# A change to a kernel

A Trainium2 kernel in raw Bass. Each change is traced through the code before it is run; then its result is given, and at the end why.

## The inputs

From the reference program:

~~~python
D_MODEL = 1024
BATCH = 1
SEQ = 512
DEPTH = 2
EXPAND = 2
D_INNER = EXPAND * D_MODEL
HEAD_DIM = 64
ROPE_THETA = 500000.0
ROPE_DIM = HEAD_DIM // 4
BLOCK = 128
EPS = 1e-6
DA_WIDTH = D_INNER // 2
DA_VDIM = 2 * HEAD_DIM
DA_HEADS = DA_WIDTH // DA_VDIM
HG_WIDTH = D_INNER - DA_WIDTH
HG_EXPAND = 128
HG_HEADS = HG_WIDTH // HG_EXPAND
HG_CHUNK = 64
SW_HEADS = D_INNER // HEAD_DIM
SW_KV_HEADS = SW_HEADS // 8
SW_WINDOW = 128
N_EVEN = (DEPTH + 1) // 2
N_ODD = DEPTH // 2
EVEN_SIZES = (DA_WIDTH, DA_WIDTH, DA_WIDTH, DA_WIDTH,
              HG_WIDTH, HG_WIDTH, HG_WIDTH, HG_WIDTH, HG_WIDTH)
ODD_SIZES = (D_INNER, SW_KV_HEADS * HEAD_DIM, SW_KV_HEADS * HEAD_DIM, D_INNER)
EVEN_IN = sum(EVEN_SIZES)
ODD_IN = sum(ODD_SIZES)
kernel_name = "hybrid_diffattn_hgrn2_swa_encoder"
_drawn_inputs = setup_inputs
def setup_inputs(seed: int = 0) -> dict:
    key = jax.random.key(seed)
    ks = jax.random.split(key, 16)
    f32 = jnp.float32
    nrm = lambda k, shp, sc: jax.random.normal(k, shp, f32) * sc
    return {
        "x": nrm(ks[0], (BATCH, SEQ, D_MODEL), 1.0),
        "norm_even": 1.0 + nrm(ks[1], (N_EVEN, D_MODEL), 0.02),
        "w_in_even": nrm(ks[2], (N_EVEN, D_MODEL, EVEN_IN), D_MODEL ** -0.5),
        "lambda_qk": nrm(ks[3], (N_EVEN, 4, HEAD_DIM), 0.1),
        "subln_w": 1.0 + nrm(ks[4], (N_EVEN, DA_VDIM), 0.02),
        "hgrn_norm_w": 1.0 + nrm(ks[5], (N_EVEN, HG_EXPAND), 0.02),
        "hgrn_lb_logits": nrm(ks[6], (2, N_EVEN, HG_WIDTH), 0.5),
        "w_out_even": nrm(ks[7], (N_EVEN, D_INNER, D_MODEL), D_INNER ** -0.5),
        "norm_odd": 1.0 + nrm(ks[8], (N_ODD, D_MODEL), 0.02),
        "w_in_odd": nrm(ks[9], (N_ODD, D_MODEL, ODD_IN), D_MODEL ** -0.5),
        "sink_logits": nrm(ks[10], (N_ODD, SW_HEADS), 0.5),
        "w_out_odd": nrm(ks[11], (N_ODD, D_INNER, D_MODEL), D_INNER ** -0.5),
        "final_norm": 1.0 + nrm(ks[12], (D_MODEL,), 0.02),
    }
def setup_inputs(seed=0):
    import zlib
    import numpy as np
    out = dict(_drawn_inputs(seed))
    spreads = {}
    factors = {'norm_even': 3.165,
     'lambda_qk': 8.0,
     'subln_w': 8.0,
     'hgrn_norm_w': 6.455,
     'norm_odd': 8.0,
     'sink_logits': 8.0,
     'final_norm': 2.893}
    for name, (base, spread) in spreads.items():
        noise = np.random.default_rng([zlib.crc32(name.encode()), seed]).standard_normal(out[name].shape)
        drawn = base * np.exp(spread * noise) if base else spread * noise
        out[name] = __import__('jax').numpy.asarray(drawn.astype(out[name].dtype))
    for name, factor in factors.items():
        out[name] = (out[name] * factor).astype(out[name].dtype)
    return out
~~~

## The kernel

This version passes the check below. Parts that the changes do not touch are left out, as marked.

~~~python
from contextlib import ExitStack
import numpy as np
import concourse.bass as bass
from concourse import mybir
ALU = mybir.AluOpType
ACT = mybir.ActivationFunctionType
AX_X = mybir.AxisListType.X
F32 = mybir.dt.float32
F32R = mybir.dt.float32r
BF16 = mybir.dt.bfloat16
U8 = mybir.dt.uint8
P = 128
SEQ = 512
DM = 1024
KT = DM // P
DI = 2 * DM
HD = 64
ROPE = HD // 4
NC = SEQ // P
HEADS = 8
# ... lines 21 to 25 left out
SCALE = HD ** -0.5
LAM_INIT = 0.8 - 0.6 * 1.0
EPS = 1e-6
MASKED = -1e30
EXP_LOG = "natural_log_exp_and_others"
DMA = 16
SWAP = list(range(ROPE // 2, ROPE)) + list(range(ROPE // 2)) + list(range(ROPE, 32))
class Count:
    def __init__(self, sem, per=0, lead=0, unit=1):
        self.sem, self.per, self.lead, self.unit = sem, per, lead, unit
    def at(self, h, n):
        return self.unit * (self.lead + self.per * h + n)
    def due(self, h, n):
        return not isinstance(self.at(h, n), int) or self.at(h, n) > 0
# ... lines 40 to 44 left out
        self.full = Count(ctx.enter_context(nc.semaphore(f"{name}_full")), per, lead)
        self.free = Count(ctx.enter_context(nc.semaphore(f"{name}_free")), per, lead)
# ... lines 47 to 51 left out
    return pe.matmul(out, lo, moving_hi, start=False, stop=stop)
class Root:
    def __init__(self, nc, ctx, name, xT, ones, eps, squares, rstd):
        sem = lambda s: Count(ctx.enter_context(nc.semaphore(f"{name}_{s}")))
# ... lines 56 to 63 left out
    def add(self, dve, k):
# ... lines 65 to 78 left out
        act.activation(self.rstd, self.rstd, ACT.Exp, scale=-0.5).then_inc(self.rooted.sem, 1)
class Unscaled:
    def __init__(self, nc, ctx, name, xT, w, hH, hL):
        sem = lambda s: Count(ctx.enter_context(nc.semaphore(f"{name}_{s}")))
# ... lines 83 to 113 left out
def even_layer(nc, w_raw, w_hi, w_lo, wn, rstd, xT, eye, ones, rope, eps, x, w_in, w_out, norm, lam, subln, hgw,
               rope_d, levels_d, eye_d, w_in_next, norm_next, over):
    with ExitStack() as ctx:
        sb = lambda name, shape, dt=F32: ctx.enter_context(nc.sbuf_tensor(name, shape, dt))
        sem = lambda name, *a, **k: Count(ctx.enter_context(nc.semaphore(name)), *a, **k)
# ... lines 119 to 126 left out
        probs = sb("probs", [P, 2, SEQ])
# ... lines 128 to 132 left out
        small = sb("small", [P, 64])
        gf, gb = sb("gf", [P, NC, LP]), sb("gb", [P, NC, LP])
        lf = sb("lf", [P, SEQ])
        keys = sb("keys", [P, 2, SEQ])
        query = sb("query", [P, SEQ])
# ... lines 138 to 148 left out
        row_max, neg_max = small[:, 0:8], small[:, 8:16]
        row_sum, weight = small[:, 16:24], small[:, 24:32]
# ... lines 151 to 159 left out
        S = [Bank(nc, ctx, "score0", 10, 0), Bank(nc, ctx, "score1", 9, 0)]
        O, W = Bank(nc, ctx, "out", 6, -4), Bank(nc, ctx, "wide", 4, -3)
        T = Bank(nc, ctx, "turn", 8, 0)
# ... lines 163 to 165 left out
        landed = sem("constants_landed", unit=DMA)
# ... lines 167 to 170 left out
        ready = sem("constants_ready")
# ... lines 172 to 181 left out
        peak, neg_peak = sem("row_max", 8), sem("neg_row_max", 4)
# ... lines 183 to 238 left out
        def _(sp):
            sp.dma_start(eye[:], eye_d).then_inc(x_landed[0].sem, DMA)
            sp.dma_start(wn[:, 0], norm).then_inc(norm_landed.sem, DMA)
            def load_x(i):
                for a in range(2):
                    part = x[2 * a * P:2 * (a + 1) * P, i * SEQ:(i + 1) * SEQ].rearrange("(t p) d -> p t d", p=P)
# ... lines 245 to 330 left out
        def _(pe):
# ... lines 332 to 579 left out
        def _(act):
# ... lines 581 to 642 left out
            def key(h, d):
                act.wait_ge(log_key.sem, log_key.at(h, d + 1))
                act.activation(soft[:, d], keys[:, d], ACT.Exp).then_inc(key_exp.sem, 1)
            def soft_max(h, t):
                act.wait_ge(neg_peak.sem, neg_peak.at(h, t + 1))
                if mixing.due(h, 4 * t):
                    act.wait_ge(mixing.sem, mixing.at(h, 4 * t))
                for c in range(2):
                    i = 2 * t + c
                    act.activation(probs[:, c], S[c][:], ACT.Exp, bias=neg_max[:, i:i + 1], scale=SCALE,
                                   accum_out=row_sum[:, i:i + 1]).then_inc(S[c].free.sem, 1)
            def weigh_second(h, t):
                act.wait_ge(mixing.sem, mixing.at(h, 4 * t + 2))
                act.activation(probs[:, 1], probs[:, 1], ACT.Copy,
                               scale=weight[:, 2 * t + 1:2 * t + 2]).then_inc(mixing.sem, 1)
# ... lines 658 to 671 left out
            def far_decays(h):
# ... lines 673 to 675 left out
                act.activation(total[:, 0], gf[:, :, P], ACT.Exp).then_inc(far_exp.sem, 1)
                act.activation(total[:, 1], gb[:, :, P], ACT.Exp).then_inc(far_exp.sem, 1)
                act.wait_ge(key_both.sem, key_both.at(h, 1))
                act.activation(chunked(soft[:, 0, 0:3 * P]), gf[:, 1:NC, 1:LP], ACT.Exp).then_inc(far_exp.sem, 1)
                act.wait_ge(far_diff.sem, far_diff.at(h, 2))
                act.activation(decay[:, 1, 0:3 * P], decay[:, 1, 0:3 * P], ACT.Exp).then_inc(far_exp.sem, 1)
                if S[0].full.due(h, 0):
                    act.wait_ge(S[0].full.sem, S[0].full.at(h, 0))
                act.activation(scaled[:, 0, 1, 0:3 * P], decay[:, 0, 0:3 * P], ACT.Exp).then_inc(far_exp.sem, 1)
                act.wait_ge(shifted.sem, shifted.at(h, 2))
                act.activation(scaled[:, 1, 1, 0:3 * P], keys[:, 1, P:4 * P], ACT.Exp).then_inc(far_exp.sem, 1)
# ... lines 687 to 698 left out
            def near_decays(h, i):
# ... lines 700 to 704 left out
                act.activation(scaled[:, i % 2], buf(i)[:, :, :], ACT.Exp).then_inc(near_exp.sem, 1)
# ... lines 706 to 723 left out
            for t, into in enumerate((decay, soft, turned, probs)):
                for i in range(2):
                    act.wait_ge(x_landed[i].sem, x_landed[i].at(0, 2 if i else 3))
                act.activation(into[:, :, :].rearrange("p a t -> p (a t)"), x_tiles[t // 2][:, t % 2, :], ACT.Square,
                               accum_out=x_squares[:, t:t + 1]).then_inc(rms.squared.sem, 1)
# ... lines 729 to 732 left out
            act.activation(lam_e, lam_e, ACT.Exp).then_inc(lam_steps.sem, 1)
# ... lines 734 to 847 left out
        def _(dve):
            dve.sem_inc(O.free.sem, 1)
            dve.sem_inc(W.free.sem, 1)
            for at, value in ((ones, 1.0), (eps, EPS), (gf[:, :, 0:1], 0.0), (gb[:, :, 0:1], 0.0)):
                dve.memset(at, value).then_inc(ready.sem, 1)
            dve.wait_ge(ready.sem, ready.at(0, 1))
            dve.tensor_copy(ones_r[:], ones).then_inc(ready.sem, 1)
# ... lines 855 to 857 left out
            def scale(h, n, into):
                bank, use = bank_of(n)
                dve.wait_ge(bank.full.sem, bank.full.at(h, use))
                dve.tensor_tensor(into, bank[:], x_rstd[:], ALU.mult).then_inc(bank.free.sem, 1)
# ... lines 862 to 865 left out
            def scale_rope():
                dve.wait_ge(rope_landed.sem, rope_landed.at(0, 1))
                dve.wait_ge(rms.rooted.sem, rms.rooted.at(0, 1))
                for i in range(2):
                    dve.tensor_tensor(rope[:, i], rope[:, i], x_rstd[:], ALU.mult).then_inc(rope_scaled.sem, 1)
                dve.wait_ge(rope_scaled.sem, rope_scaled.at(0, 2))
            def first_lambda():
                dve.wait_ge(landed.sem, landed.at(0, 5))
                pairs = yn[:, 0:4 * HD].rearrange("p (a c d) -> p a c d", a=2, c=2)
                prod = yn[:, 4 * HD:6 * HD].rearrange("p (a d) -> p a d", a=2)
                dve.tensor_tensor(prod, pairs[:, :, 0, :], pairs[:, :, 1, :], ALU.mult).then_inc(lam_steps.sem, 1)
                dve.wait_ge(lam_steps.sem, lam_steps.at(0, 1))
                dve.tensor_reduce(lam_e, prod, AX_X, ALU.add).then_inc(lam_steps.sem, 1)
            def last_lambda():
                dve.tensor_copy(level_mask[:], mask_raw).then_inc(ready.sem, 1)
# ... lines 881 to 883 left out
                dve.tensor_scalar(lam_t, lam_t, LAM_INIT, None, ALU.add).then_inc(lam_steps.sem, 1)
                dve.wait_ge(lam_steps.sem, lam_steps.at(0, 5))
                dve.wait_ge(ready.sem, ready.at(0, 6))
            def gates(h, d):
# ... lines 888 to 894 left out
                dve.tensor_tensor(keys[:, d], lf[:], keys[:, d], ALU.subtract).then_inc(log_key.sem, 1)
                for c in range(NC):
                    dve.tensor_tensor_scan(g[:, c, 1:LP], ones, lf[:, c * P:(c + 1) * P], 0.0, ALU.mult,
                                           ALU.add).then_inc(summed.sem, 1)
            def maxima(h, t):
                if neg_peak.due(h, t):
                    dve.wait_ge(neg_peak.sem, neg_peak.at(h, t))
                for c in range(2):
                    i = 2 * t + c
                    dve.wait_ge(S[c].full.sem, S[c].full.at(h, t + 1))
                    dve.tensor_reduce(row_max[:, i:i + 1], S[c][:], AX_X, ALU.max).then_inc(peak.sem, 1)
                dve.wait_ge(peak.sem, peak.at(h, 2 * t + 2))
                dve.tensor_scalar(neg_max[:, 2 * t:2 * t + 2], row_max[:, 2 * t:2 * t + 2], -SCALE, None,
                                  ALU.mult).then_inc(neg_peak.sem, 1)
# ... lines 909 to 911 left out
            def weigh(h, t):
# ... lines 913 to 917 left out
                dve.reciprocal(weight[:, 2 * t:2 * t + 2], row_sum[:, 2 * t:2 * t + 2]).then_inc(mixing.sem, 1)
                dve.wait_ge(mixing.sem, mixing.at(h, 4 * t + 1))
                dve.tensor_tensor(b, b, lam_t, ALU.mult).then_inc(mixing.sem, 1)
            def mixes(h, t):
# ... lines 922 to 925 left out
                dve.scalar_tensor_tensor(out=mix[:], in0=probs[:, 0], scalar=weight[:, 2 * t:2 * t + 1],
                                         in1=probs[:, 1], op0=ALU.mult, op1=ALU.subtract).then_inc(mixing.sem, 1)
            def add_out(h, js):
                for j in js:
# ... lines 930 to 933 left out
                    dve.tensor_tensor(xT[:, j], xT[:, j], bank[:], ALU.add).then_inc(bank.free.sem, 1)
            def normalize(h, m):
# ... lines 936 to 939 left out
                dve.scalar_tensor_tensor(out=yn[:], in0=O[:], scalar=w[:, 0:1], in1=rstd[:], op0=ALU.mult,
                                         op1=ALU.mult).then_inc(O.free.sem, 1)
            def gate_and_split(h, m):
# ... lines 943 to 946 left out
                dve.scalar_tensor_tensor(out=yn[:], in0=yn[:], scalar=factor, in1=gate[:], op0=ALU.mult,
                                         op1=ALU.mult).then_inc(count.sem, 1)
# ... lines 949 to 958 left out
            def rotate(h, n):
# ... lines 960 to 964 left out
                dve.tensor_tensor(turned[:, 0], bank[:], rope[:, 0], ALU.mult).then_inc(roped.sem, 1)
                dve.stream_shuffle(turned[:, 1], bank[:], SWAP).then_inc(bank.free.sem, 1)
                dve.wait_ge(bank.free.sem, bank.free.at(h, use))
                dve.tensor_tensor(turned[:, 1], turned[:, 1], rope[:, 1], ALU.mult).then_inc(roped.sem, 1)
                dve.wait_ge(roped.sem, roped.at(h, i + 2))
                dve.tensor_tensor(turned[:, 0], turned[:, 0], turned[:, 1], ALU.add).then_inc(roped.sem, 1)
# ... lines 971 to 978 left out
            def shift_keys(h):
# ... lines 980 to 983 left out
                dve.tensor_tensor(chunked(keys[:, 1]), chunked(keys[:, 1]), gb[:, :, 0:P],
                                  ALU.add).then_inc(shifted.sem, 1)
            def far_differences(h):
# ... lines 987 to 992 left out
                dve.tensor_tensor(chunked(decay[:, 0, 0:3 * P]), edge(gf), chunked(keys[:, 0, 0:3 * P]),
                                  ALU.add).then_inc(far_diff.sem, 1)
            def both_keys(h):
# ... lines 996 to 998 left out
                dve.tensor_tensor(key_sum, soft[:, 0], soft[:, 1], ALU.add).then_inc(key_both.sem, 1)
            def place_diagonal(h):
# ... lines 1001 to 1003 left out
                dve.tensor_tensor(att_diag, chunked(S[0][:]), eye[:].unsqueeze(1).broadcast_to([P, NC, P]),
                                  ALU.mult).then_inc(S[0].free.sem, 1)
            def far_scale(h):
# ... lines 1007 to 1010 left out
                mul = lambda out, a, b: dve.tensor_tensor(out, a, b, ALU.mult).then_inc(far_scaled.sem, 1)
                by = lambda out, a, s: dve.tensor_scalar(out, a, s, None, ALU.mult).then_inc(far_scaled.sem, 1)
# ... lines 1013 to 1021 left out
            def near_differences(h, i):
# ... lines 1023 to 1032 left out
                dve.tensor_tensor(key_left, mid_f, key_f, ALU.add).then_inc(near_diff.sem, 1)
# ... lines 1034 to 1036 left out
            def near_scale(h, i):
                dve.wait_ge(near_exp.sem, near_exp.at(h, i + 1))
                dve.tensor_tensor(scaled[:, i % 2, 1], query[:], scaled[:, i % 2, 1],
                                  ALU.mult).then_inc(near_scaled.sem, 1)
# ... lines 1041 to 1045 left out
            def low_out(h, m):
                dve.wait_ge(o_high.sem, o_high.at(h, m + 1))
                hi, lo = (last_hi[:, m], last_lo[m]) if final(h) else (o_hi[:, m], o_lo[:, m])
# ... lines 1049 to 1054 left out
            def place_level(h, i):
# ... lines 1056 to 1060 left out
                dve.sem_inc(place_go.sem, 1)
# ... lines 1062 to 1238 left out
            for j in range(1, KT):
                add_out(HEADS, [j])
                over.raw.split_low(dve, j - 1)
            over.raw.split_low(dve, KT - 1)
            for j in range(1, KT):
                rms_next.add(dve, j)
def odd_layer(nc, w_raw, w_hi, w_lo, rstd, xT, eye, rope, eps, w_in, w_out, norm_out, sink_d, band_d, out, over):
    with ExitStack() as ctx:
        sb = lambda name, shape, dt=F32: ctx.enter_context(nc.sbuf_tensor(name, shape, dt))
        sem = lambda name, *a, **k: Count(ctx.enter_context(nc.semaphore(name)), *a, **k)
        SLOTS = 4
        hH, hL = over.hH, over.hL
        w_raw = w_raw + [sb("w_raw3", [P, KT, P])]
        w_hi, w_lo = w_hi + [sb("w_hi3", [P, KT, P], F32R)], w_lo + [sb("w_lo3", [P, KT, P], F32R)]
# ... lines 1253 to 1259 left out
        probs = sb("probs2", [P, 2, 2, 3 * P])
# ... lines 1261 to 1265 left out
        vt = sb("vt2", [P, SEQ])
        turned = sb("turned2", [P, 2, SEQ])
        soft = sb("soft2", [P, 2, SEQ])
# ... lines 1269 to 1280 stand in the diff
        T = [Bank(nc, ctx, f"odd_turn{a}", 8, a) for a in range(2)]
        O, W = Bank(nc, ctx, "odd_out", 4), Bank(nc, ctx, "odd_wide", 6, -5)
        ready, landed = sem("odd_constants_ready"), sem("odd_constants_landed", unit=DMA)
        w_in_sem = over.w_landed
        load_go = sem("odd_load_go")
# ... lines 1286 to 1292 stand in the diff
        rope_scaled = sem("rope_scaled")
        sink_shift, sink_exp = sem("sink_shifted", 2), sem("sink_exp", 2)
        weighed = sem("weighed", 4)
        probs_high = [sem(f"turned_probs_high{a}", 8) for a in range(2)]
# ... lines 1297 to 1308 left out
        final_landed, stores = sem("final_norm_landed", unit=DMA), sem("stored", unit=DMA)
# ... lines 1310 to 1333 left out
        def window(t):
            lo, hi = max(0, t - 1), min(NC - 1, t + 1)
            return lo, hi - lo + 1
        def tile_use(half, t):
            return NC * half + t + 1
# ... lines 1339 to 1342 left out
        def _(sp):
            def load(h, n):
                if n != 1:
                    sp.wait_ge(w_low.sem, w_low.at(h, n - SLOTS))
                sp.sem_inc(load_go.sem, 1)
# ... lines 1348 to 1350 left out
                else:
                    col = (KT * P, gates + KT * P, P, gates + P)[(n - 1) % 4] + (h + (n - 1) // 4) * P
                s = slot(n)
                sp.dma_start(w_raw[s][:], w_cols[:, :, bass.ds(col, P)]).then_inc(w_in_sem[s].sem, DMA)
            def load_out(h, m):
                if o_low.due(h, m - 1):
                    sp.wait_ge(o_low.sem, o_low.at(h, m - 1))
                sp.sem_inc(load_go.sem, 1)
                row = m * DM + h * P
                sp.dma_start(o_raw[:, m], w_out[bass.ds(row, P), :]).then_inc(o_in[m].sem, DMA)
            def load_last(m):
# ... lines 1362 to 1364 left out
                sp.dma_start(w_raw[s][:, :, :].rearrange("p k c -> p (k c)"),
                             w_out[row:row + P, :]).then_inc(w_in_sem[s].sem, DMA)
            def move_q(h, half, roped_to):
                sp.wait_ge(roped.sem, roped.at(h, roped_to))
                for c in range(2):
                    for i in range(2):
                        sp.dma_start(qs[HD * i:HD * i + HD, half, c, :].bitcast(F32),
                                     parts[HD * c:HD * c + HD, i, :].bitcast(F32)).then_inc(q_moved.sem, DMA)
            def move_k(g, roped_to):
                sp.wait_ge(roped.sem, roped.at(0, roped_to))
                for c in range(2):
                    to = ks[:, (2 * g + c) * 2 * SEQ:(2 * g + c + 1) * 2 * SEQ].rearrange("p (i t) -> p i t", i=2)
                    for i in range(2):
                        sp.dma_start(to[HD * i:HD * i + HD].bitcast(F32),
# ... lines 1379 to 1385 stand in the diff
            load(0, 3)
            move_k(1, 0)
            def iteration(h, zeroth, last):
                for n in (4,) if zeroth else (3, 4):
# ... lines 1390 to 1395 left out
                sp.sem_inc(load_go.sem, 1)
                move_q(h, 1, 5)
                if not last:
# ... lines 1399 to 1402 left out
                    sp.wait_ge(S[1].full.sem, S[1].full.at(h, tile_use(0, 3)))
                    sp.sem_inc(load_go.sem, 1)
# ... lines 1405 to 1409 left out
            sp.dma_start(w_final, norm_out.broadcast_to([P, DM])).then_inc(final_landed.sem, DMA)
            for t, scalar_n, vector_n in ((0, 0, 2), (1, 1, 3)):
# ... lines 1412 to 1414 left out
                sp.dma_start(out[t * P:(t + 1) * P, :], rows[t]).then_inc(stores.sem, DMA)
            for t, i, kept, n in ((2, 0, kept_scalar, 2), (2, 1, kept_vector, 4), (3, 1, kept_vector, 5)):
                sp.wait_ge(kept.sem, kept.at(0, n))
                sp.dma_start(out[t * P:(t + 1) * P, i * SEQ:(i + 1) * SEQ],
                             rows[t][:, i * SEQ:(i + 1) * SEQ]).then_inc(stores.sem, DMA)
            sp.wait_ge(stores.sem, stores.at(0, 6))
        @block.tensor
        def _(pe):
            def proj(h, n, first=0, end=KT):
# ... lines 1424 to 1432 left out
                for k in range(first, end):
                    mm = split_product(pe, bank[:], w_hi[s][:, k], w_lo[s][:, k], hH[:, k], hL[:, k],
                                       k == 0, k == KT - 1)
                if end == KT:
                    mm.then_inc(bank.full.sem, through(h, n))
            def scores(h, half, t):
                lo, n = window(t)
                if t == 0:
                    pe.wait_ge(q_moved.sem, q_moved.at(h, 4 * half))
                for a in range(2):
                    if S[a].free.due(h, tile_use(half, t) - 1):
                        pe.wait_ge(S[a].free.sem, S[a].free.at(h, tile_use(half, t) - 1))
# ... lines 1445 to 1461 stand in the diff
                        mm = pe.transpose(T[a][:, j * P:(j + 1) * P], probs[:, t % 2, a, j * P:(j + 1) * P], eye[:])
                    mm.then_inc(T[a].full.sem, 1)
            def values(h, half, t, group):
                lo, n = window(t)
                if t % 2 == 0 and O.free.due(h, 2 * half + t // 2):
                    pe.wait_ge(O.free.sem, O.free.at(h, 2 * half + t // 2))
                for a in range(2):
                    pe.wait_ge(T[a].free.sem, T[a].free.at(h, tile_use(half, t)))
                at = O[:, (t % 2) * 2 * P:(t % 2 + 1) * 2 * P]
                for j in range(n):
                    value = v[:, lo + j, 2 * half + group].rearrange("p i f -> p (i f)")
                    for part in range(2):
                        mm = pe.matmul(at, value, probsT[:, part, j].rearrange("p a q -> p (a q)"),
                                       start=j == 0 and part == 0, stop=j == n - 1 and part == 1)
                if t % 2 == 1:
                    mm.then_inc(O.full.sem, 1)
            def turn_weight(h_before, before, use):
# ... lines 1479 to 1481 left out
                for t in range(NC):
                    mm = pe.transpose(W[:, t * P:(t + 1) * P], spread[:, 2 * t:2 * t + 2].rearrange("p a f -> p (a f)"),
                                      eye[:])
# ... lines 1485 to 1494 left out
            def turn_values(g):
# ... lines 1496 to 1498 left out
                for c in range(NC):
                    mm = pe.transpose(T[0][:, c * P:(c + 1) * P], vt[:, c * P:(c + 1) * P], eye[:])
                mm.then_inc(v_turned.sem, 1)
            def first_head():
                proj(0, -3)
                turn_values(0)
                proj(0, -2)
# ... lines 1506 to 1512 stand in the diff
                pe.wait_ge(v_kept.sem, v_kept.at(0, 2))
                turns(0, 0, 0)
                scores(0, 0, 1)
# ... lines 1516 to 1604 left out
            def last_values(t):
                lo, n = window(t)
                if t == 2:
                    pe.wait_ge(PB[1].free.sem, PB[1].free.at(HEADS - 1, 1))
                for a in range(2):
                    pe.wait_ge(T[a].free.sem, T[a].free.at(HEADS - 1, tile_use(1, t)))
# ... lines 1611 to 1625 left out
            def turn_back(t, i):
                bank, use = ROWS[t, i]
                pe.wait_ge(bank.free.sem, bank.free.at(HEADS - 1, use - 1))
                for k in range(4):
                    added_bank, added_use = ADDED[t // 2, i][k // 2]
                    pe.wait_ge(added_bank.free.sem, added_bank.free.at(HEADS - 1, added_use))
                    mm = pe.transpose(bank[:, k * P:(k + 1) * P], xT[:, 4 * i + k, t * P:(t + 1) * P], eye[:])
# ... lines 1633 to 1687 left out
        def _(act):
# ... lines 1689 to 1695 left out
            def high_out(h, m):
                act.wait_ge(o_in[m].sem, o_in[m].at(h, 1))
                act.wait_ge(W.full.sem, W.full.at(h, 6))
# ... lines 1699 to 1711 stand in the diff
                    act.wait_ge(T[a].full.sem, T[a].full.at(h, tile_use(half, t)))
                    act.activation(probsT[:, 0, 0:n, a], chunked(T[a][:, 0:n * P]),
                                   ACT.Copy).then_inc(probs_high[a].sem, 1)
# ... lines 1715 to 1727 left out
            def exp_sink(h, half):
                act.wait_ge(sink_shift.sem, sink_shift.at(h, half + 1))
                at = weight[:, 8 * half:8 * half + 8]
                act.activation(at, at, ACT.Exp).then_inc(sink_exp.sem, 1)
# ... lines 1732 to 1797 left out
            def exp_pair_sink(p):
                act.wait_ge(pair_shift.sem, pair_shift.at(0, p + 1))
                at = weight[:, 8 + 4 * p:12 + 4 * p]
                act.activation(at, at, ACT.Exp).then_inc(pair_exp.sem, 1)
# ... lines 1802 to 1810 left out
            def square_rows(p, ats):
                for n, (t, i) in ats:
                    act.wait_ge(row_turned[p].sem, row_turned[p].at(0, n))
                    act.activation(ks[:, (2 * t + i) * SEQ:(2 * t + i + 1) * SEQ], ROWS[t, i][0][:], ACT.Square,
                                   accum_out=row_squares[:, t, i:i + 1]).then_inc(row_squared[p].sem, 1)
            def root_rows(p):
                at = row_rstd[:, 2 * p:2 * p + 2]
                act.wait_ge(row_rooted[p].sem, row_rooted[p].at(0, 1))
                act.activation(at, at, ACT.Ln, bias=eps, scale=1.0 / DM).then_inc(row_rooted[p].sem, 1)
                act.wait_ge(row_rooted[p].sem, row_rooted[p].at(0, 2))
                act.activation(at, at, ACT.Exp, scale=-0.5).then_inc(row_rooted[p].sem, 1)
            def scale_weighted(t, i, n):
# ... lines 1823 to 1825 left out
                act.activation(at, at, ACT.Copy, scale=row_rstd[:, t:t + 1]).then_inc(kept_scalar.sem, 1)
# ... lines 1827 to 1861 left out
            act.dma_start(out[3 * P:4 * P, 0:SEQ], rows[3][:, 0:SEQ]).then_inc(stores.sem, DMA)
        @block.vector
        def _(dve):
            def scale_rope():
                dve.wait_ge(over.rope_landed.sem, over.rope_landed.at(0, 1))
                for i in range(2):
                    dve.tensor_tensor(rope[:, i], rope[:, i], rstd[:], ALU.mult).then_inc(rope_scaled.sem, 1)
                dve.wait_ge(rope_scaled.sem, rope_scaled.at(0, 2))
            def take_values(g):
# ... lines 1871 to 1873 left out
                dve.tensor_tensor(vt[:], PB[1][:], rstd[:], ALU.mult).then_inc(PB[1].free.sem, 1)
            def scale_gate(h, n, half, weight_use=None):
# ... lines 1876 to 1879 left out
                dve.tensor_tensor(gate[:, half], bank[:], rstd[:], ALU.mult).then_inc(bank.free.sem, through(h, n))
            ROTATED = {-5: -15, -3: -10, -1: -5, 0: 0, 1: 0, 3: 5}
            def rotate(h, n):
# ... lines 1883 to 1887 left out
                dve.tensor_tensor(turned[:, 0], bank[:], rope[:, 0], ALU.mult).then_inc(roped.sem, 1)
                dve.stream_shuffle(turned[:, 1], bank[:], SWAP).then_inc(bank.free.sem, through(h, n))
                dve.wait_ge(bank.free.sem, bank.free.at(h, use))
                dve.tensor_tensor(turned[:, 1], turned[:, 1], rope[:, 1], ALU.mult).then_inc(roped.sem, 1)
                dve.wait_ge(roped.sem, roped.at(h, i + 2))
                dve.tensor_tensor(turned[:, 0], turned[:, 0], turned[:, 1], ALU.add).then_inc(roped.sem, 1)
            def part(h, n):
# ... lines 1895 to 1899 left out
                    dve.wait_ge(q_moved.sem, q_moved.at(0, 0))
                elif n > 0:
                    dve.wait_ge(q_moved.sem, q_moved.at(h, 4 * (n // 2)))
                dve.tensor_copy(parts[:, 0], turned[:, 0]).then_inc(roped.sem, 1)
# ... lines 1904 to 1920 stand in the diff
                    dve.wait_ge(probs_high[a].sem, probs_high[a].at(h, tile_use(half, t)))
                    dve.tensor_tensor(probsT[:, 1, 0:n, a], chunked(T[a][:, 0:n * P]),
                                      probsT[:, 0, 0:n, a].bitcast(F32), ALU.subtract).then_inc(T[a].free.sem, 1)
            def keep_values(g):
                dve.wait_ge(v_high.sem, v_high.at(0, g + 1))
# ... lines 1926 to 1932 stand in the diff
            def weigh(h, half):
# ... lines 1934 to 1940 stand in the diff
            def add_halves(h, half, i):
                dve.wait_ge(swap.sem, swap.at(h, 4 * half + 2 * i + 2))
                by_head = O[:].rearrange("p (t a q) -> p t a q", t=2, a=2)
                to = chunked(summed[:])[:, 2 * i:2 * i + 2]
                dve.tensor_tensor(to[0:HD], by_head[0:HD, :, 0], swapped[0:HD, 0:2],
                                  ALU.add).then_inc(added.sem, 1)
                dve.tensor_tensor(to[HD:P], by_head[HD:P, :, 1], swapped[HD:P, 0:2],
                                  ALU.add).then_inc(O.free.sem, 1)
            def apply_weight(h, before, use):
                dve.wait_ge(W.full.sem, W.full.at(h, use))
                dve.tensor_tensor(gated[:, before], W[:], gate[:, before], ALU.mult).then_inc(W.free.sem, 1)
            def scale_y(h_before, before, h, use):
# ... lines 1953 to 1955 left out
                dve.tensor_tensor(gated[:, before], gated[:, before], summed[:], ALU.mult).then_inc(scaled_y.sem, 1)
# ... lines 1957 to 1960 left out
            def add_out(h, j):
# ... lines 1962 to 1964 left out
                dve.tensor_tensor(xT[:, j], xT[:, j], bank[:], ALU.add).then_inc(bank.free.sem, 1)
# ... lines 1966 to 1977 left out
            low(0, -2)
            rotate(0, -5)
            part(0, -5)
# ... lines 1981 to 1989 stand in the diff
            take_values(1)
            low(0, 0)
            low(0, 1)
            def half_step(h, half, zeroth, last):
# ... lines 1994 to 2018 left out
                if first:
                    part(0, -1)
# ... lines 2021 to 2024 left out
                if not zeroth:
                    rotate(h, 2 * half + 1)
                    part(h, 2 * half + 1)
# ... lines 2028 to 2031 left out
                if first:
                    low(0, 2)
                    part(0, 0)
                elif zeroth:
                    rotate(0, 3)
                    part(0, 3)
# ... lines 2038 to 2066 left out
            def add_late(j, bank, use):
                dve.wait_ge(bank.full.sem, bank.full.at(HEADS - 1, use))
                dve.tensor_tensor(xT[:, j], xT[:, j], bank[:], ALU.add).then_inc(bank.free.sem, 1)
# ... lines 2070 to 2073 left out
            def add_last_halves():
                dve.wait_ge(swap.sem, swap.at(HEADS - 1, 8))
                by_head = PB[1][:].rearrange("p (t a q) -> p t a q", t=2, a=2)
                to = chunked(summed[:])[:, 2:4]
                dve.tensor_tensor(to[0:HD], by_head[0:HD, :, 0], swapped[0:HD, 0:2],
                                  ALU.add).then_inc(added.sem, 1)
# ... lines 2080 to 2086 stand in the diff
            def weigh_pair(p):
# ... lines 2088 to 2094 stand in the diff
            def gate_pair(p):
                dve.wait_ge(PB[1].free.sem, PB[1].free.at(HEADS - 1, 1))
                dve.wait_ge(added.sem, added.at(HEADS - 1, 2 + p + 1))
                if p:
# ... lines 2099 to 2101 left out
                dve.tensor_tensor(gated[:, 1, pair(p)], gate[:, 1, pair(p)], summed[:, pair(p)],
                                  ALU.mult).then_inc(pair_gated.sem, 1)
            def weight_pair(p):
                dve.wait_ge(W.full.sem, W.full.at(HEADS - 1, 7 + p))
                dve.wait_ge(pair_gated.sem, pair_gated.at(0, p + 1))
                dve.tensor_tensor(gated[:, 1, pair(p)], gated[:, 1, pair(p)], W[:, pair(p)],
                                  ALU.mult).then_inc(W.free.sem, 1)
# ... lines 2109 to 2112 left out
            def add_two(p, j):
                bank, use = TWO[p, j]
                dve.wait_ge(bank.full.sem, bank.full.at(HEADS - 1, use))
                dve.tensor_tensor(xT[:, j:j + 2, pair(p)], xT[:, j:j + 2, pair(p)], chunked(bank[:], 2 * P),
                                  ALU.add).then_inc(bank.free.sem, 1)
            def sum_rows(p):
                at = slice(2 * p, 2 * p + 2)
                dve.wait_ge(row_squared[p].sem, row_squared[p].at(0, 4))
                dve.tensor_tensor(row_rstd[:, at], row_squares[:, at, 0], row_squares[:, at, 1],
                                  ALU.add).then_inc(row_rooted[p].sem, 1)
            def weight_rows(t, i, n):
                cols = slice(i * SEQ, (i + 1) * SEQ)
                dve.wait_ge(row_squared[t // 2].sem, row_squared[t // 2].at(0, n))
                dve.tensor_tensor(rows[t][:, cols], ROWS[t, i][0][:], w_final[:, cols],
                                  ALU.mult).then_inc(row_weighted.sem, 1)
            def scale_weighted(t, i, n):
# ... lines 2129 to 2131 left out
                dve.tensor_scalar(at, at, row_rstd[:, t:t + 1], None, ALU.mult).then_inc(kept_vector.sem, 1)
            def keep_rows(t, i):
                cols = slice(i * SEQ, (i + 1) * SEQ)
                dve.wait_ge(row_rooted[t // 2].sem, row_rooted[t // 2].at(0, 3))
                dve.scalar_tensor_tensor(out=rows[t][:, cols], in0=ROWS[t, i][0][:], scalar=row_rstd[:, t:t + 1],
                                         in1=w_final[:, cols], op0=ALU.mult, op1=ALU.mult).then_inc(kept_vector.sem, 1)
# ... lines 2138 to 2193 left out
def hybrid_encoder(nc, x, norm_even, w_in_even, lambda_qk, subln_w, hgrn_norm_w, w_out_even, norm_odd, w_in_odd,
                   sink_logits, w_out_odd, final_norm, rope_d, levels_d, eye_d, band_d, out):
    with ExitStack() as ctx:
        sb = lambda name, shape, dt=F32: ctx.enter_context(nc.sbuf_tensor(name, shape, dt))
        xT = sb("xT", [P, KT, SEQ])
        eye, ones, eps = sb("eye", [P, P]), sb("ones", [P, P]), sb("eps", [P, 1])
        rope = sb("rope", [P, 2, SEQ])
        rstd, wn = sb("rstd", [P, SEQ]), sb("wn", [P, 2, KT])
        w_raw = [sb(f"w_raw{i}", [P, KT, P]) for i in range(3)]
        w_hi, w_lo = ([sb(f"w_{part}{i}", [P, KT, P], F32R) for i in range(3)] for part in ("hi", "lo"))
        over = Handover(nc, ctx, xT, wn, ones[:], eps[:], rstd[:])
        even_layer(nc, w_raw, w_hi, w_lo, wn, rstd, xT, eye, ones[:], rope, eps[:], x, w_in_even,
                   w_out_even, norm_even, lambda_qk, subln_w,
                   hgrn_norm_w, rope_d, levels_d, eye_d, w_in_odd, norm_odd, over)
        odd_layer(nc, w_raw, w_hi, w_lo, rstd, xT, eye, rope, eps[:], w_in_odd, w_out_odd, final_norm, sink_logits,
                  band_d, out, over)
def constants():
    f32 = np.float32
    inv = f32(500000.0) ** (-np.arange(0, ROPE, 2, dtype=f32) / f32(ROPE))
    ang = np.arange(SEQ, dtype=f32)[None, :] * inv[:, None].astype(f32)
    cos, sin = np.cos(ang).astype(f32), np.sin(ang).astype(f32)
    rope = np.zeros((P, 2, SEQ), f32)
# ... lines 2216 to 2218 left out
        rope[base:base + n, 0] = rope[base + n:base + 2 * n, 0] = cos
        rope[base:base + n, 1] = -sin
        rope[base + n:base + 2 * n, 1] = sin
    i = np.arange(P)
# ... lines 2223 to 2229 stand in the diff
    import concourse.bacc as bacc
    from concourse.bass_utils import run_bass_kernel_spmd as run
    x, w_in_even, w_out_even = np.asarray(x), np.asarray(w_in_even), np.asarray(w_out_even)
    assert x.shape == (1, SEQ, DM) and np.asarray(hgrn_lb_logits).shape[1] == 1
    column = lambda a, n: np.ascontiguousarray(np.asarray(a).reshape(n, P).T)
    const = constants()
    arrays = {
        "x": x[0], "norm_even": column(norm_even, KT), "w_in_even": w_in_even[0],
        "lambda_qk": np.asarray(lambda_qk).reshape(1, 4 * HD), "subln_w": column(subln_w, 1),
        "hgrn_norm_w": column(hgrn_norm_w, 1), "w_out_even": w_out_even[0], "norm_odd": column(norm_odd, KT),
        "w_in_odd": np.asarray(w_in_odd)[0], "sink_logits": np.asarray(sink_logits).reshape(1, 2 * PAIRS),
        "w_out_odd": np.asarray(w_out_odd)[0], "final_norm": np.asarray(final_norm).reshape(1, DM),
        "rope": const["rope"], "levels": const["levels"], "eye": const["eye"], "band": const["band"],
# ... lines 2243 to 2245 left out
    for name, a in arrays.items():
        feeds[f"in_{name}"] = a = np.ascontiguousarray(a)
# ... lines 2248 to 2251 left out
~~~

## The check

Each version is built for the chip and then run in the instruction-level simulator with its race detector on. The run must end, and the outputs must be finite and agree with the reference within bounds. A version can fail by a data race, a semaphore race, a deadlock, NaN or inf, wrong values, a read of memory that it has not written, or a refusal by the build. The simulator fills memory that was never written with NaN and refuses most reads of bytes that still belong to an earlier tile.

## Change 1, to the kernel above

~~~diff
--- before.py
+++ after.py
@@ -1269,12 +1269,12 @@
         small = sb("small2", [P, 64])
         sink, neg_sink = sb("sink", [P, 2 * PAIRS]), sb("neg_sink", [P, 2 * PAIRS])
         row_squares, row_rstd = sb("row_squares", [P, NC, 2]), sb("row_rstd", [P, NC])
-        band_raw = sb("band_raw", [P, 2, P])
-        band, eye_b = sb("band", [P, 2, P], BF16), sb("eye_b", [P, P], BF16)
+        band = sb("band", [P, 3 * P])
+        lowest = sb("lowest", [P, 2, 2])
         w_final = soft[:, :, :].rearrange("p a t -> p (a t)")
         rows = [w[:, :, :].rearrange("p k c -> p (k c)") for w in w_raw]
         swapped = vt[:].rearrange("p (t q) -> p t q", q=P)
-        row_max, neg_max = small[:, 0:16], small[:, 16:32]
+        neg_max = small[:, 16:32]
         row_sum, weight = small[:, 32:48], small[:, 48:64]
         PB = over.PB
         S = [Bank(nc, ctx, f"odd_score{a}", 8) for a in range(2)]
@@ -1286,7 +1286,8 @@
         w_high, w_low = sem("odd_weights_high", 4, 3), sem("odd_weights_low", 4, 3)
         o_in = [sem(f"odd_out_weights{m}_landed", 1, 0, unit=DMA) for m in range(2)]
         o_high, o_low = sem("odd_out_weights_high", 2), sem("odd_out_weights_low", 2)
-        peak, neg_peak = sem("odd_row_max", 16), sem("odd_neg_row_max", 8)
+        softened = [sem(f"odd_probs_ready{a}", 8) for a in range(2)]
+        lowered, mask_go = sem("odd_sinks_taken", 2), sem("odd_mask_go")
         roped = sem("odd_roped", 10, 15)
         k_moved, q_moved = sem("odd_k_moved", unit=DMA), sem("odd_q_moved", 8, 4, unit=DMA)
         v_turned, v_kept = sem("odd_v_turned"), sem("odd_v_kept")
@@ -1379,7 +1380,7 @@
                                      parts[HD * c:HD * c + HD, :, :].bitcast(F32)).then_inc(k_moved.sem, DMA)
             load(0, 1)
             sp.dma_start(sink[:], sink_d.broadcast_to([P, 2 * PAIRS])).then_inc(landed.sem, DMA)
-            sp.dma_start(band_raw[:], band_d).then_inc(landed.sem, DMA)
+            sp.dma_start(band[:], band_d).then_inc(landed.sem, DMA)
             move_k(0, -10)
             move_q(0, 0, -5)
             load(0, 2)
@@ -1445,17 +1446,13 @@
                     at, query = S[a][:, 0:n * P], qs[:, half, a, t * P:(t + 1) * P]
                     for part in range(2):
                         keys = ks[:, bass.ds((2 * key_head(h, half) + part) * SEQ + lo * P, n * P)]
-                        mm = pe.matmul(at, query, keys, start=part == 0, stop=False)
-                    if t > 0:
-                        mm = pe.matmul(S[a][:, 0:P], eye_b[:], band[:, 0], start=False, stop=t == NC - 1)
-                    if t < NC - 1:
-                        mm = pe.matmul(S[a][:, (n - 1) * P:n * P], eye_b[:], band[:, 1], start=False, stop=True)
+                        mm = pe.matmul(at, query, keys, start=part == 0, stop=part == 1)
                     mm.then_inc(S[a].full.sem, 1)
             def turns(h, half, t):
                 _, n = window(t)
                 for a in range(2):
                     use = tile_use(half, t)
-                    pe.wait_ge(S[a].free.sem, S[a].free.at(h, tile_use(half, t)))
+                    pe.wait_ge(softened[a].sem, softened[a].at(h, tile_use(half, t)))
                     if T[a].free.due(h, use - 1):
                         pe.wait_ge(T[a].free.sem, T[a].free.at(h, use - 1))
                     for j in range(n):
@@ -1506,7 +1503,6 @@
                 proj(0, -1)
                 turn_values(1)
                 proj(0, 0, 0, 3)
-                pe.wait_ge(ready.sem, ready.at(0, 3))
                 pe.wait_ge(k_moved.sem, k_moved.at(0, 4))
                 scores(0, 0, 0)
                 proj(0, 0, 3)
@@ -1699,13 +1695,12 @@
                 act.activation(o_hi[:, m], o_raw[:, m], ACT.Copy).then_inc(o_high.sem, 1)
             def soft_max(h, half, t):
                 _, n = window(t)
-                act.wait_ge(neg_peak.sem, neg_peak.at(h, tile_use(half, t)))
                 for a in range(2):
                     i = 8 * half + 2 * t + a
-                    if T[a].full.due(h, tile_use(half, t) - 2):
-                        act.wait_ge(T[a].full.sem, T[a].full.at(h, tile_use(half, t) - 2))
-                    act.activation(probs[:, t % 2, a, 0:n * P], S[a][:, 0:n * P], ACT.Exp, bias=neg_max[:, i:i + 1],
-                                   scale=SCALE, accum_out=row_sum[:, i:i + 1]).then_inc(S[a].free.sem, 1)
+                    at = probs[:, t % 2, a, 0:n * P]
+                    act.wait_ge(S[a].free.sem, S[a].free.at(h, tile_use(half, t)))
+                    act.activation(at, at, ACT.Exp, bias=neg_max[:, i:i + 1], scale=-1.0,
+                                   accum_out=row_sum[:, i:i + 1]).then_inc(softened[a].sem, 1)
             def high_turn(h, half, t):
                 _, n = window(t)
                 for a in range(2):
@@ -1904,17 +1899,25 @@
                 dve.wait_ge(roped.sem, roped.at(h, i + 4))
                 dve.tensor_tensor(parts[:, 1], turned[:, 0], parts[:, 0].bitcast(F32),
                                   ALU.subtract).then_inc(roped.sem, 1)
+            def take_sinks(h, half):
+                if S[1].free.due(h, 4 * half - 4):
+                    dve.wait_ge(S[1].free.sem, S[1].free.at(h, 4 * half - 4))
+                dve.tensor_copy(lowest[:, half], neg_sink[:, bass.ds(2 * KT * half + 2 * h, 2)]).then_inc(lowered.sem, 1)
             def maxima(h, half, t):
-                _, n = window(t)
-                i = 8 * half + 2 * t
+                lo, n = window(t)
+                i, at = 8 * half + 2 * t, (lo - t + 1) * P
+                if t == 0:
+                    take_sinks(h, half)
+                    dve.wait_ge(lowered.sem, lowered.at(h, half + 1))
                 for a in range(2):
                     dve.wait_ge(S[a].full.sem, S[a].full.at(h, tile_use(half, t)))
-                    dve.tensor_reduce(row_max[:, i + a:i + a + 1], S[a][:, 0:n * P], AX_X,
-                                      ALU.max).then_inc(peak.sem, 1)
-                dve.wait_ge(peak.sem, peak.at(h, i + 2))
-                sinks = neg_sink[:, bass.ds(2 * KT * half + 2 * h, 2)]
-                dve.scalar_tensor_tensor(out=neg_max[:, i:i + 2], in0=row_max[:, i:i + 2], scalar=-SCALE, in1=sinks,
-                                         op0=ALU.mult, op1=ALU.min).then_inc(neg_peak.sem, 1)
+                    if T[a].full.due(h, tile_use(half, t) - 2):
+                        dve.wait_ge(T[a].full.sem, T[a].full.at(h, tile_use(half, t) - 2))
+                    dve.sem_inc(mask_go.sem, 1)
+                    dve.tensor_tensor_reduce(out=probs[:, t % 2, a, 0:n * P], in0=S[a][:, 0:n * P],
+                                             in1=band[:, at:at + n * P], scale=-SCALE, scalar=lowest[:, half, a:a + 1],
+                                             op0=ALU.add, op1=ALU.min,
+                                             accum_out=neg_max[:, i + a:i + a + 1]).then_inc(S[a].free.sem, 1)
             def low_turn(h, half, t):
                 _, n = window(t)
                 for a in range(2):
@@ -1926,7 +1929,8 @@
                 dve.tensor_tensor(v[:, :, 2 * g:2 * g + 2, 1], T[0][:].rearrange("p (c e f) -> p c e f", e=2, f=HD),
                                   v[:, :, 2 * g:2 * g + 2, 0].bitcast(F32), ALU.subtract).then_inc(v_kept.sem, 1)
             def shift_sink(h, half):
-                dve.wait_ge(neg_peak.sem, neg_peak.at(h, tile_use(half, NC - 1)))
+                for a in range(2):
+                    dve.wait_ge(S[a].free.sem, S[a].free.at(h, tile_use(half, NC - 1)))
                 sinks = sink[:, bass.ds(2 * KT * half + 2 * h, 2)].unsqueeze(1).broadcast_to([P, NC, 2])
                 by_tile = lambda ap: ap[:, 8 * half:8 * half + 8].rearrange("p (t a) -> p t a", a=2)
                 dve.tensor_tensor(by_tile(weight), by_tile(neg_max), sinks, ALU.add).then_inc(sink_shift.sem, 1)
@@ -1934,7 +1938,7 @@
                 at = slice(8 * half, 8 * half + 8)
                 dve.wait_ge(sink_exp.sem, sink_exp.at(h, half + 1))
                 for a in range(2):
-                    dve.wait_ge(S[a].free.sem, S[a].free.at(h, tile_use(half, NC - 1)))
+                    dve.wait_ge(softened[a].sem, softened[a].at(h, tile_use(half, NC - 1)))
                 dve.tensor_tensor(weight[:, at], weight[:, at], row_sum[:, at], ALU.add).then_inc(weighed.sem, 1)
                 dve.wait_ge(weighed.sem, weighed.at(h, 2 * half + 1))
                 dve.reciprocal(weight[:, at], weight[:, at]).then_inc(weighed.sem, 1)
@@ -1981,9 +1985,7 @@
             low(0, -1)
             dve.wait_ge(landed.sem, landed.at(0, 2))
             dve.tensor_scalar(neg_sink[:], sink[:], -1.0, None, ALU.mult).then_inc(ready.sem, 1)
-            dve.tensor_copy(band[:], band_raw[:]).then_inc(ready.sem, 1)
-            dve.tensor_copy(eye_b[:], eye[:]).then_inc(ready.sem, 1)
-            dve.wait_ge(ready.sem, ready.at(0, 3))
+            dve.wait_ge(ready.sem, ready.at(0, 1))
             rotate(0, -3)
             keep_values(0)
             part(0, -3)
@@ -2080,7 +2082,8 @@
                 dve.tensor_tensor(to[HD:P], by_head[HD:P, :, 1], swapped[HD:P, 0:2],
                                   ALU.add).then_inc(PB[1].free.sem, 1)
             def shift_pair_sink(p):
-                dve.wait_ge(neg_peak.sem, neg_peak.at(HEADS - 1, tile_use(1, 2 * p + 1)))
+                for a in range(2):
+                    dve.wait_ge(S[a].free.sem, S[a].free.at(HEADS - 1, tile_use(1, 2 * p + 1)))
                 sinks = sink[:, 2 * KT + 2 * (HEADS - 1):2 * KT + 2 * HEADS].unsqueeze(1).broadcast_to([P, 2, 2])
                 by_tile = lambda ap: ap[:, 8 + 4 * p:12 + 4 * p].rearrange("p (t a) -> p t a", a=2)
                 dve.tensor_tensor(by_tile(weight), by_tile(neg_max), sinks, ALU.add).then_inc(pair_shift.sem, 1)
@@ -2088,7 +2091,7 @@
                 at = slice(8 + 4 * p, 12 + 4 * p)
                 dve.wait_ge(pair_exp.sem, pair_exp.at(0, p + 1))
                 for a in range(2):
-                    dve.wait_ge(S[a].free.sem, S[a].free.at(HEADS - 1, tile_use(1, 2 * p + 1)))
+                    dve.wait_ge(softened[a].sem, softened[a].at(HEADS - 1, tile_use(1, 2 * p + 1)))
                 dve.tensor_tensor(weight[:, at], weight[:, at], row_sum[:, at], ALU.add).then_inc(pair_weighed.sem, 1)
                 dve.wait_ge(pair_weighed.sem, pair_weighed.at(0, 2 * p + 1))
                 dve.reciprocal(weight[:, at], weight[:, at]).then_inc(pair_weighed.sem, 1)
@@ -2223,7 +2226,7 @@
     levels = np.stack([(i[:, None] >> l + 1 == i[None, :] >> l + 1) & (i[:, None] >> l != i[None, :] >> l)
                        for l in range(LEVELS)], 1).astype(f32)
     q, k = i[:, None], i[None, :]
-    band = np.stack([np.where(k >= q, 0.0, MASKED), np.where(k <= q, 0.0, MASKED)], 1).astype(f32)
+    band = np.concatenate([np.where(k >= q, 0.0, MASKED), 0.0 * (q + k), np.where(k <= q, 0.0, MASKED)], 1).astype(f32)
     return {"rope": rope, "levels": levels, "eye": np.eye(P, dtype=f32), "band": band}
 def kernel(x, norm_even, w_in_even, lambda_qk, subln_w, hgrn_norm_w, hgrn_lb_logits, w_out_even, norm_odd, w_in_odd,
            sink_logits, w_out_odd, final_norm):
~~~

### Trace

1. The hunks in diff order.
 - Tiles: `band_raw`, the BF16 `band` and `eye_b` go; F32 `band` [P, 384] and `lowest` [P, 2, 2] come; `row_max` goes and `neg_max` stays.
 - Semaphores: `peak` and `neg_peak` are replaced by `softened[0..1]` (8 per head), `lowered` (2 per head) and `mask_go`.
 - SP: the band DMA now targets `band`.
 - PE: the two mask matmuls go, `stop=part == 1`, `turns` waits on `softened`, and `first_head` loses the `ready` 3 wait.
 - ACT: `soft_max` works in place on `probs`, after `S[a].free`.
 - DVE: `take_sinks` is added, and `maxima` becomes a fused add, scale and min that writes `probs` and `neg_max` and frees S.
 - DVE: `shift_sink`, `weigh`, `shift_pair_sink` and `weigh_pair` get new waits, and the constant preparation shrinks.
 - Host: the band becomes three side-by-side blocks.

2. Space. The removed tiles take 1024 + 512 + 256 = 1792 bytes per partition. The added ones take 1536 + 16 = 1552. The total shrinks. Semaphores grow from two to four, a net increase of two; the full list is not printed, but the even layer's semaphores are entered in their own `ExitStack`.

3. Is the mask slice right? `at = (lo - t + 1) * P`.
 - For t=0, lo=0 and n=2, so at=128 and the slice is columns 128:384, meaning zeros and then `k <= q`. The keys are tiles 0 and 1, so the next tile gets `k <= q`, as before.
 - For t=1, lo=0 and n=3, so the slice is 0:384: `k >= q`, zeros, `k <= q`.
 - For t=3, lo=2 and n=2, so the slice is 0:256: `k >= q`, zeros.
 All stay inside 384 columns. Concatenating on axis 1 gives [128, 384], matching the tile; `0.0 * (q + k)` broadcasts to [128, 128]. The DRAM declaration of `band_d` lies in left-out lines.

4. Is the arithmetic the same? The fused instruction has `op0=ALU.add`, `scale=-SCALE`, `op1=ALU.min` and start value `lowest`. With the scale applied to the sum, out is -SCALE*(S+band), and a masked element is +1.25e29. The accumulator is min(-sink, min of out), which is the old min(-SCALE*max, neg_sink). ACT then takes exp(-out + neg_max) = exp(SCALE*S - max), which is 0 for masked elements. If instead the scale touched only in0, masked values would be -1e30 and the result would be wrong; the signs chosen in both `scale=-SCALE` and `scale=-1.0` fit the first reading. The definition of this builder is not in the printed lines, and the Trainium skill does not say where its scale enters.

5. Is the new operand mix legal? in0 is PSUM, and in1, the scalar and both outputs are SBUF. The Trainium skill's page "PSUM — Partial Sum Buffer" allows VectorE at most one tensor input from PSUM, and there is exactly one. A [P, 1] scalar is read per partition. Everything is F32 and starts at partition 0.

6. Who writes `band`, `neg_sink` and `lowest` first? Sink and band DMAs each add 16 to `landed`, and DVE waits `landed.at(0, 2)` = 32, the full sum of both, before any `maxima`. `neg_sink` increments `ready` to 1 and `ready.at(0, 1)` is waited. `take_sinks` copies two columns and `lowered.at(h, half + 1)` is waited: 1 and 2 for head 0, 15 and 16 for head 7. That matches one copy per half. The same-engine read after write on DVE is therefore fenced by a semaphore, which the Trainium skill's "VectorE: DVE Perf Modes" demands.

7. Can `take_sinks` overwrite `lowest` too early? Half 0 of head 1 waits `S[1].free` at 8 + 0 - 4 = 4, which is tile 4 of head 0, the last reader of `lowest[:, 0]` with a=1. Half 1 of head 1 waits 8, the last tile of head 0. In `maxima` the a=0 instruction is issued before a=1 on the same in-order DVE queue, and a held start-to-start gap covers the a=0 read, which begins its stream earlier. For head 0 the values are -4 and 0, not due, and nothing was read before.

8. Is `probs` reused safely? The slot is `t % 2`, with four tiles per half, so use u shares with u-2. Before writing, DVE waits `T[a].full` at u-2: uses 1 and 2 give -1 and 0, skipped; use 3 waits 1; use 8 waits 6; head 1 use 1 waits 7. The full count comes from transposes that read the slot after waiting `softened[a]` at u-2, which ACT raised after its in-place exp. So DVE follows both ACT and PE. ACT waits `S[a].free` at u, which is raised when the fused instruction completes, so it sees `probs` and `neg_max`. PE waits `softened` at u before transposing. The removed ACT wait on T is covered through DVE.

9. Is the S bank safe? The only printed reader during the heads is now DVE, and it raises `S[a].free` once per tile, 8 per head, the same count as ACT did. PE waits use-1 before overwriting. ACT no longer touches the bank, so a PE write cannot meet it. Accumulation: part 0 has `start=True` and part 1 `stop=True`, over all n*128 ≤ 384 columns, one bank.

10. Do waits that once implied softmax completion still hold? `weigh` reads `row_sum` and now waits `softened` at tile 4 or 8. `weigh_pair` waits `softened` at `tile_use(1, 2p+1)` = 6 or 8. `shift_sink` and `shift_pair_sink` need only `neg_max`, and both S counters are waited. Other users of `S.free` in the tail are in left-out lines; their bank meaning is unaltered.

11. What of overwriting `neg_max` and `row_sum` in the next head? ACT read `neg_max` at use u-8, which lies behind `T.full` at u-2 through `softened`. DVE's own read in `shift_sink` precedes `sink_exp`, which `weigh` waits for. `row_sum` is read by `weigh` on DVE, and ACT's next write waits an `S.free` raised by a later DVE instruction, the relation `neg_peak` gave before.

12. Can DVE's new wait on `T.full` close a cycle? For use 3, PE must finish `turns` of use 1, which needs `softened` 1, from ACT after DVE use 1. In `first_head`, `turns(0, 0, 0)` stands before `scores(0, 0, 1)`, so use u's scores come after the turns of u-1 there, and the u-2 count is already on its way when S is full. The turns of u-2 need `low_turn` of u-3, whose place in `half_step` is left out. With that one-behind order, the DVE wait asks for nothing issued later than its `S.full` wait.

13. Removed blocks. The PE wait `ready` 3 guarded `band` and `eye_b`, which PE no longer reads; `eye` comes from the even layer. The DVE `ready` wait drops to 1 with one increment left. `mask_go` is only incremented, at most 128 times, with no printed waiter, like `load_go`; it merely stands between two waits and the instruction.

14. Weighing. No printed line shows an unordered pair, a miscount or an illegal operand. The riskiest access is DVE's write of `probs`, closed by `T[a].full.at(h, tile_use(half, t) - 2)` together with PE's `softened` wait. Remaining doubt lies in the fused builder's scale and pointer start value, and in the unseen order of `half_step`. The forecast is a pass.

Verdict before the run: it passes the check (chance of passing: 76 in 100).

### Result

The version passed the check. It also gave the right result on a Trainium2 chip.

## Why change 1 passed

A near version failed with a data race:

~~~text
PsumBankConflict: PSUM bank conflict (core 0): PE WRITE(bank_odd_score0) and the earlier DVE READ(bank_odd_score0) both use PSUM bank 2, partitions 0-31, and nothing orders them: the earlier instruction is DVE instruction #1928 and engine PE is only synchronized with DVE instructions through #1927.
[cut]
~~~

From that version to this one (the hunks that bear on the fault; 5 others are left out):

~~~diff
--- before.py
+++ after.py
@@ -1919,6 +1918,5 @@
                                              in1=band[:, at:at + n * P], scale=-SCALE, scalar=lowest[:, half, a:a + 1],
                                              op0=ALU.add, op1=ALU.min,
-                                             accum_out=neg_max[:, i + a:i + a + 1]).then_inc(masked[a].sem, 1)
-                    dve.sem_inc(S[a].free.sem, 1)
+                                             accum_out=neg_max[:, i + a:i + a + 1]).then_inc(S[a].free.sem, 1)
             def low_turn(h, half, t):
                 _, n = window(t)
~~~

The riskiest point is returning the score bank to PE. In this version DVE is its reader in `maxima`, and PE may overwrite it once `S[a].free` reaches the count that `scores` waits for with `tile_use(half, t) - 1`. The line that keeps this right is the end of the fused instruction, `accum_out=neg_max[:, i + a:i + a + 1]).then_inc(S[a].free.sem, 1)`: the read itself carries the increment, so the count rises when the read is complete.

The near version put `then_inc(masked[a].sem, 1)` on that instruction and freed the bank with a following `dve.sem_inc(S[a].free.sem, 1)`. The message shows the effect. PE writes `bank_odd_score0` against DVE read #1928, while PE is synchronized only through #1927. The read is likely the fused instruction of `maxima` and the write a score matmul; the message does not name the source lines.

The deciding rule is in the skill page "PSUM — Partial Sum Buffer": a sequencer-only semaphore operation waits for earlier instructions to be dispatched, not completed, so the increment belongs on the engine instruction. That page states it for a producing matmul; the message shows it for a DVE reader. By the page, the near version's pattern can collide on a chip; that was not run. This version's chip run gave the right result.

The trace in hindsight. The forecast was right. Steps 8 and 9 decided it: `S[a].free` is "raised when the fused instruction completes", and PE waits for it before overwriting.

Step 8 is false where it says "uses 1 and 2 give -1 and 0, skipped", "use 3 waits 1; use 8 waits 6" and "head 1 use 1 waits 7". `T` is built with lead `a`, so those values fit `T[0]` only. `T[1]` gives 0 and 1, so use 2 does wait; then 2, 7 and 8. The ordering argument stands.

Step 4 rested on a guess about `scale`; the right values settle that it works here. Step 12 rested on the left-out order in `half_step`; the run ended, so no cycle closed. Step 10 left the tail's users of `S.free` unseen. Step 7's "held start-to-start gap" has no support: every operand in `maxima` starts at partition 0, so no start quadrant changes and the a=1 instruction is not held; no fault followed from it.

To carry over. When the release of a PSUM bank moves to another engine, check that the increment PE waits for is attached to the instruction that reads the bank, to a later compute instruction of that engine or to a drain, not to a separate semaphore increment after it with no wait or drain between.
